# A change to a kernel

A Trainium2 kernel in Tile. Each change is traced through the code before it is run; then its result is given, and at the end why.

## The inputs

From the reference program:

~~~python
D_MODEL = 1024
BATCH = 1
SEQ = 256
DEPTH = 2
N_META = 16
BLOCK = 128
PAD = BLOCK - N_META
ROPE_THETA = 10000.0
NORM_EPS = 1e-6
MASK_VALUE = -1e30
MLA_HEADS = 8
MLA_Q_LORA = 256
MLA_KV_LORA = 128
MLA_NOPE = 64
MLA_ROPE = 32
MLA_V = 64
MLA_QK = MLA_NOPE + MLA_ROPE
SB_HEADS = 8
SB_HEAD_DIM = 64
DIFF_HEADS = 4
DIFF_HEAD_DIM = 64
DIFF_V_DIM = 2 * DIFF_HEAD_DIM
N_BRANCHES = 3
MLA_OUT = MLA_HEADS * MLA_V
SB_OUT = SB_HEADS * SB_HEAD_DIM
DIFF_QK = DIFF_HEADS * 2 * DIFF_HEAD_DIM
DIFF_OUT = DIFF_HEADS * DIFF_V_DIM
BRANCH_WIDTH = MLA_OUT + SB_OUT + DIFF_OUT
D_FF = 4 * D_MODEL
IN_SIZES = (MLA_Q_LORA, MLA_KV_LORA, MLA_ROPE,
            SB_OUT, SB_OUT, SB_OUT,
            DIFF_QK, DIFF_QK, DIFF_OUT,
            N_BRANCHES * D_MODEL)
IN_COLS = sum(IN_SIZES)
MOBA_HEAD_DIM = 128
MOBA_HEADS = D_MODEL // (2 * MOBA_HEAD_DIM)
MOBA_BLOCK = 256
MOBA_TOPK = 3
MOBA_QBLOCK = 32
GLA_DV = 128
GLA_HEADS = D_MODEL // (2 * GLA_DV)
GLA_DK = GLA_DV // 2
def setup_inputs(seed=0):
    out = dict(first_inputs(seed))
    for name, value in second_inputs(seed + 1).items():
        if name != "x":
            out[name + "_2"] = value
    return out
def setup_inputs(seed=0):
    import zlib
    import numpy as np
    out = dict(_drawn_inputs(seed))
    spreads = {}
    factors = {'mla_cq_norm_g': 8.0,
     'mla_ckv_norm_g': 6.136,
     'mla_q_norm_g': 8.0,
     'mla_k_norm_g': 7.693,
     'diff_q_norm_g': 3.447,
     'diff_k_norm_g': 3.57,
     'diff_out_norm_g': 3.11,
     'gate_b': 6.011,
     'rpe_bias_2': 10.772,
     'ev_gk_b_2': 8.0,
     'ev_norm_2': 27.923,
     'od_a_log_2': 3.989,
     'od_norm_2': 34.313}
    for name, (base, spread) in spreads.items():
        noise = np.random.default_rng([zlib.crc32(name.encode()), seed]).standard_normal(out[name].shape)
        drawn = base * np.exp(spread * noise) if base else spread * noise
        out[name] = __import__('jax').numpy.asarray(drawn.astype(out[name].dtype))
    for name, factor in factors.items():
        out[name] = (out[name] * factor).astype(out[name].dtype)
    return out
~~~

## The kernel

This version passes the check below. Parts that the changes do not touch are left out, as marked.

~~~python
import math
from contextlib import ExitStack
from itertools import chain, cycle
import numpy as np
import concourse.bass as bass
import concourse.tile as tile
from concourse import mybir
F32 = mybir.dt.float32
F32R = mybir.dt.float32r
BF16 = mybir.dt.bfloat16
I32 = mybir.dt.int32
AF = mybir.ActivationFunctionType
ALU = mybir.AluOpType
AX = mybir.AxisListType
PSUM = bass.MemoryType.PSUM
MUL, ADD, SUB, MAX = ALU.mult, ALU.add, ALU.subtract, ALU.max
LNEXP, EXPTANH, SILU = "natural_log_exp_and_others", "exp_and_others", "silu_and_others"
TABLED = (AF.Exp, AF.Ln, AF.Tanh, AF.Silu)
D = 1024
KD = 8
T = 272
S = 256
NM = 16
NEG = -1e30
EPS = 1e-6
ALPHA = float(4 ** 0.25)
NX = 28
NF = 4
# ... lines 29 to 34 stand in the diff
    k, m = w.shape
    return w.reshape(k // 128, 128, m // 128, 128).transpose(2, 1, 0, 3)
def colvec(v):
    return v.reshape(-1, 128).T
def constants():
    f = np.float32
    eye = np.eye(128, dtype=f)
    c = {}
    c["ident"] = eye
    k, j = np.meshgrid(np.arange(128), np.arange(128), indexing="ij")
    c["nsuf"] = np.where(k >= j, f(-1), f(0))
    c["nones"] = np.full((128, 128), -1, f)
    c["ones"] = np.ones((128, 128), f)
    c["mcaus"] = np.where(j <= k, f(0), f(NEG))
    c["mstrT"] = np.where(k < j, f(0), f(NEG))
    r64 = np.zeros((128, 128), f)
    for b in range(2):
        for i in range(32):
            r64[b * 64 + 32 + i, b * 64 + i] = -1
# ... lines 54 to 62 left out
    for d, nm in ((32, "32"), (64, "64")):
        half = d // 2
        inv = np.exp(f(-math.log(10000.0)) * (f(2.0) * np.arange(half, dtype=f) / f(d))).astype(f)
# ... lines 66 to 79 left out
    on = np.zeros((128, 240), f)
# ... lines 81 to 88 left out
    sq = np.zeros((128, 10, 8), f)
    for p in range(128):
        for ch in range(4):
            sq[p, ch, 2 * ch + p // 64] = 1
            sq[p, 6 + ch, 2 * ch + p // 64] = 1
        for ch in range(2):
            sq[p, 4 + ch, 4 * ch + p // 32] = 1
    c["selq"] = sq.reshape(128, 80)
# ... lines 97 to 107 left out
def constants2():
# ... lines 109 to 111 left out
    c["ident"] = np.eye(128, dtype=f)
    c["ones"] = np.ones((128, 128), f)
    same = k // 64 == j // 64
# ... lines 115 to 126 left out
    c["iotax"] = np.tile(np.arange(NX, dtype=f), (128, 1))
    c["offx"] = np.tile(64 * (np.arange(NX, dtype=f) + 1), (128, 1))
# ... lines 129 to 139 left out
    same = k // 64 == j // 64
# ... lines 141 to 151 left out
def constants_odd():
# ... lines 153 to 161 left out
    half = np.zeros((128, 128), f)
    half[0:8, :64] = 1
    half[32:40, 64:] = 1
    c["half"] = half
    return c
def masks2():
# ... lines 168 to 170 left out
    c["ident"] = np.eye(128, dtype=f)
# ... lines 172 to 185 left out
SMALL2 = [("ada_b", 96), ("lmg", 16), ("lmb", 16), ("lfg", 16), ("lfb", 16), ("gkb", 2), ("evn", 1),
          ("conv", 96), ("odn", 1), ("alog", 1), ("dtb", 1), ("rb", 128), ("rpe", 4), ("gkw", 256)]
def layout2(f, o):
# ... lines 189 to 194 left out
    d = {
        "ada_b": t2(f["ada_b_2"]), "lmg": t2(f["ln_mix_g_2"]), "lmb": t2(f["ln_mix_b_2"]),
        "lfg": t2(f["ln_ffn_g_2"]), "lfb": t2(f["ln_ffn_b_2"]),
# ... lines 198 to 204 left out
    o["small2"] = np.concatenate([d[n] for n, _ in SMALL2], 1)
# ... lines 206 to 220 left out
    o["router"] = f["moe_router_w_2"].reshape(2, 8, 128, 64).transpose(0, 2, 1, 3)
# ... lines 222 to 229 left out
def prep(i):
# ... lines 231 to 255 left out
    sm = []
    for l in range(2):
# ... lines 258 to 261 left out
        sm += [colvec(f["ln1_g"][l]), colvec(f["mla_cq_norm_g"][l]), colvec(f["mla_ckv_norm_g"][l]),
# ... lines 263 to 266 left out
    o["small"] = np.concatenate(sm, 1)
# ... lines 268 to 273 left out
SM_W = sum(n for _, n in SM_NAMES)
class Prog:
    def __init__(self, tc, ap, dbg=None):
        self.tc, self.nc, self.ap, self.dbg = tc, tc.nc, ap, dbg or {}
        self.cur_set, self.in_set, self.ln, self.affs = None, [], None, 0
# ... lines 279 to 285 left out
    def act(self, out, src, func, **k):
        i = self.nc.scalar.activation(out, src, func, **k).ins
        if func in TABLED and not self.tc.in_control_flow:
            if self.cur_set:
                self.after(i, self.cur_set)
            self.in_set.append(i)
# ... lines 292 to 294 left out
    def act_set(self, name):
        p = self.nc.scalar.preload_act_table_set(name).ins
        for i in self.in_set or ([self.cur_set] if self.cur_set else []):
            self.after(p, i)
        self.cur_set, self.in_set = p, []
    def split(self, hi, lo, src):
        self.act(hi, src, AF.Copy)
        self.nc.vector.tensor_tensor(lo, src, hi.bitcast(F32), op=SUB)
    def wload(self, src, n):
        nc = self.nc
        raw = self.p_wraw.tile([128, 1024], F32, name="wraw")
        nc.sync.dma_start(out=raw[:, :n], in_=src)
# ... lines 307 to 310 left out
    def lin(self, ps, w, xh, xl, nk, first=True, last=True, k0=0):
# ... lines 312 to 315 left out
            self.mm(ps, hi[:, c], xl(k), False, False)
        for k in range(k0, nk):
            self.mm(ps, lo[:, k * 128:(k + 1) * 128], xh(k), False, last and k == nk - 1)
    def rsq(self, out, ps, scale, newton=False, eps=EPS):
        nc = self.nc
        n = [ps.shape[0], ps.shape[1]]
        if not newton:
            self.act(out, ps, AF.Ln, scale=scale, bias=self.eps[:n[0]])
            self.act(out, out, AF.Exp, scale=-0.5)
            return
        v = self.p_tmp.tile([128, T], F32, name="rs_v", tag="t")[:n[0], :n[1]]
        if isinstance(eps, float):
            nc.vector.tensor_scalar(v, ps, scale, eps, op0=MUL, op1=ADD)
        else:
            nc.vector.scalar_tensor_tensor(v, ps, scale, eps, op0=MUL, op1=ADD)
        self.rsqrt(out, v)
    def rsqrt(self, out, v):
        nc = self.nc
# ... lines 334 to 343 stand in the diff
            t = self.pool(ctx, "out", 1).tile([128, KD, S], F32, name="out")
            for k in range(KD):
                self.scaled_by(self.nc.vector, t[:, k], self.x[:, k], gb, k)
                if k % chunk == chunk - 1:
                    eng.dma_start(out=self.ap[name][:, k - chunk + 1:k + 1], in_=t[:, k - chunk + 1:k + 1])
    def dump(self, name):
        if name in self.dbg:
            self.store(name, 8, self.nc.gpsimd)
    def pool(self, ctx, name, bufs, **k):
        return ctx.enter_context(self.tc.tile_pool(name=name, bufs=bufs, reuse_waits="tile", **k))
    def load_consts(self, pool, name, table):
        off, w = pack(table)
        t = pool.tile([128, w], F32, name=name)
        self.nc.scalar.dma_start(out=t, in_=self.ap[name])
        return {n: t[:, o:o + w] for n, (o, w) in off.items()}
    def load_masks(self, pool, tmp, name, table):
        off, w = pack(table)
        raw = tmp.tile([128, 1024], F32, name="wraw")[:, :w]
# ... lines 362 to 365 left out
    def setup(self, ctx):
# ... lines 367 to 373 left out
        t = self.p_res.tile([128, sum(n for _, n in SMALL2)], F32, name="sm2")
# ... lines 375 to 378 left out
    def pools1(self, ctx):
        nc, ap = self.nc, self.ap
        P = lambda *a, **k: self.pool(ctx, *a, **k)
# ... lines 382 to 394 left out
        self.act_set(SILU)
        self.act(self.cb, self.cb, AF.Silu)
        self.act_set(LNEXP)
# ... lines 398 to 402 left out
        sm = self.p_c.tile([128, 2 * SM_W], F32, name="sm")
        nc.scalar.dma_start(out=sm, in_=ap["small"])
        self.c = self.load_consts(self.p_c, "cst", CONST)
        self.sm = []
        off = 0
        for l in range(2):
            d = {}
            for n, w in SM_NAMES:
                d[n] = sm[:, off:off + w]
                off += w
            self.sm.append(d)
        self.identb = self.p_c.tile([128, 128], BF16, name="identb")
        nc.vector.tensor_copy(self.identb, self.c["ident"])
# ... lines 416 to 418 left out
    def scaled(self, g, N):
# ... lines 420 to 427 left out
        for k in range(KD):
            sq = self.p_tmp3.tile([128, T], F32, name="sq")[:, :N]
            self.act(sq, self.xT[:, k, :N], AF.Square)
            self.mm(ss, self.c["ones"], sq, k == 0, k == KD - 1)
# ... lines 432 to 434 left out
    def transpose_v(self, src, heads, dv, groups):
        nc = self.nc
        v = self.p_v.tile([128, 2, 512], F32, name="v")
        for t in range(2):
            ps = self.ps_s.tile([128, 512], F32, name="s")
            for c in range(4):
                nc.tensor.transpose(ps[:, c * 128:(c + 1) * 128], src[:, c, t * 128:(t + 1) * 128], self.c["ident"])
            nc.vector.tensor_copy(v[:, t], ps)
        z = self.meta_bd(src, heads, dv)
# ... lines 444 to 446 left out
        for c in range(4):
            g = c * groups // 4
            nc.tensor.transpose(ps[:n, c * 128:(c + 1) * 128], z[:, c, g * n:(g + 1) * n], self.c["ident"])
        nc.vector.tensor_copy(vm[:n], ps[:n])
        return v, vm
    def meta_bd(self, src, heads, dv):
# ... lines 453 to 456 left out
        for h in range(heads):
            c, r = h // per, (h % per) * dv
            nc.vector.tensor_copy(z[r:r + dv, c, h * NM:(h + 1) * NM], src[r:r + dv, c, S:T])
        return z
    def block1(self, l):
        nc, c, sm = self.nc, self.c, self.sm[l]
        ap = self.ap
        last = l == 1
        N = S if last else T
        one, tmp, tmp3 = self.p_one, self.p_tmp, self.p_tmp3
        hh, hl, ms = self.scaled(sm["ln1"], T)
# ... lines 468 to 484 left out
        def small_norm(raw, ps_list, g, n, dim):
            ss = self.ps_s.tile([128, 512], F32, name="s")[:, :n]
            m = len(ps_list)
            for j, ps in enumerate(ps_list):
                nc.vector.tensor_copy(raw[:, j, :n], ps)
                sq = tmp3.tile([128, T], F32, name="sq")[:, :n]
                self.act(sq, ps, AF.Square)
                self.mm(ss, c["ones"], sq, j == 0, j == m - 1)
# ... lines 493 to 500 left out
        small_norm(cq, [proj("cq", 0, N), proj("cq", 1, N)], sm["cqg"], N, 256)
# ... lines 502 to 505 left out
        small_norm(ckv, [proj("ckv", 0, T)], sm["ckvg"], T, 128)
        self.split(ckh, ckl, ckv)
        tiles = [(0, 128), (128, 128)] + ([] if last else [(256, 16)])
        class Sums:
            def __init__(q, bank, sel0, row, scaled):
                q.row = slice(row, row + 8)
                q.k = bank[q.row, :T]
                q.q = bank[:, 400 + 24 * (row > 0):424 + 24 * (row > 0)]
# ... lines 514 to 516 left out
            def key(q, ps, j, rows=128):
                sq = tmp3.tile([128, T], F32, name="sq")
                self.act(sq[:rows], ps[:rows], AF.Square)
                self.mm(q.k, c["selk"][:rows, j * 8:(j + 1) * 8], sq[:rows], False, False)
            def query(q, ps, j):
                sq = tmp3.tile([128, T], F32, name="sq")[:, :N]
                self.act(sq, ps, AF.Square)
                w = c["selq"][:, (q.sel0 + j) * 8:(q.sel0 + j + 1) * 8]
                for ti, (t0, tn) in enumerate(tiles):
                    self.mm(q.q[:tn, ti * 8:ti * 8 + 8], sq[:, t0:t0 + tn], w, False, False)
# ... lines 527 to 538 left out
            def keys(q, dim):
                rk = tmp.tile([40, T], F32, name="rk", tag="t")[q.row]
                self.rsq(rk, q.k, 1.0 / dim, newton=True, eps=q.eps[1])
                def spread(h, n):
                    ps = self.ps_s.tile([128, 512], F32, name="s")[:, :T]
                    w = 128 // n
                    for i in range(n):
                        self.mm(ps[w * i:w * i + w], c["ident"][q.row, q.row.start + h + i:q.row.start + h + i + 1].to_broadcast([8, w]), rk)
                    return ps
                return spread
        def rope(dst, src, d, n):
            ps = self.ps_s.tile([128, 512], F32, name="s")[:, :n]
            self.mm(ps, c["r%d" % d], src)
            t = tmp3.tile([128, T], F32, name="rt", tag="f")[:, :n]
            nc.vector.tensor_tensor(t, ps, c["sin%d" % d][:, :n], op=MUL)
            if not isinstance(dst, list):
                nc.vector.tensor_tensor(dst, src, c["cos%d" % d][:, :n], op=MUL)
                nc.vector.tensor_tensor(dst, dst, t, op=ADD)
                return
            nc.vector.tensor_tensor(src, src, c["cos%d" % d][:, :n], op=MUL)
            for i, o in enumerate(dst):
                nc.vector.tensor_tensor(o, src[32 * i:32 * i + 32], t[32 * i:32 * i + 32], op=ADD)
        krr = self.p_P.tile([128, T], F32, name="krr", tag="ptm")
        bank = self.ps_q.tile([128, 512], F32, name="k")
        nc.vector.memset(bank[:40, :T], 0.0)
        nc.vector.memset(bank[:, 400:448], 0.0)
        sa = Sums(bank, 0, 0, False)
        sd = Sums(bank, 6, 32, True)
# ... lines 567 to 569 left out
        nc.vector.tensor_scalar(t, t, sm["krg"], None, op0=MUL)
        rope(krr, t, 32, T)
        dq = self.p_qk.tile([128, 4, T], F32, name="dq", tag="q")
        for j in range(4):
# ... lines 574 to 576 left out
            nc.vector.tensor_scalar(t, ps, sm["dqg"], None, op0=MUL)
# ... lines 578 to 581 left out
        for j in range(8):
            ps = self.ps_mm.tile([128, 512], F32, name="mm")[:, :T]
            self.lin(ps, (wu[0][:, j * 128:], wu[1][:, j * 128:]), lambda k: ckh[:, 0], lambda k: ckl[:, 0], 1)
            if j < 4:
                sa.key(ps, j)
                self.act(kn[:, j], ps, AF.Copy, scale=sm["kng"])
# ... lines 588 to 592 left out
        for j in range(6):
# ... lines 594 to 598 left out
            if j < 4:
                for i in range(2):
                    p = slice(64 * i, 64 * i + 64)
                    self.act(qa[:64, 2 * j + i, :N], ps[p], AF.Copy, scale=sm["qng"][p])
            else:
                t = tmp3.tile([128, T], F32, name="pre", tag="f")[:, :N]
                self.act(t, ps, AF.Copy, scale=sm["qrg"])
# ... lines 606 to 621 left out
        def softmax(rq, g, score):
            P, sums = {}, {}
            for ti, (t0, tn) in enumerate(tiles):
                rs4 = rq[:tn, ti, 4 * g:4 * g + 4]
                mx = tmp.tile([128, 4], F32, name="mx")[:tn]
                sums[ti] = s4 = tmp.tile([128, 4], F32, name="sm%d" % ti)[:tn]
# ... lines 628 to 652 left out
        def pv(P, v, g, hg, dv):
# ... lines 654 to 656 left out
            x0 = self.p_P.tile([128, 4, 256], F32, name="pt0")
            xm = self.p_P.tile([64, T], F32, name="ptm")
            ident = c["ident"]
            ps = self.ps_a.tile([128, 512], F32, name="a")
            for j in range(hg):
                nc.tensor.transpose(ps[:, j * 128:(j + 1) * 128], P[0][:, j, 0:128], ident)
            nc.vector.tensor_copy(x1[:, :hg].rearrange("p a b -> p (a b)"), ps[:, :hg * 128])
            for i in range(hg // 2):
                ps = self.ps_a.tile([128, 512], F32, name="a")
                for j in range(4):
                    nc.tensor.transpose(ps[:, j * 128:(j + 1) * 128], P[j % 2][:, i * 2 + j // 2, 128:256], ident)
                self.act(x0[:, i * 2:i * 2 + 2].rearrange("p a b -> p (a b)"), ps, AF.Copy)
            ps = self.ps_a.tile([128, 512], F32, name="a")[:, :T]
            for ti, (t0, tn) in enumerate(tiles):
                src = P[ti][:, 0:hg] if ti == 2 else P[ti][:, 0:hg, S:T]
                m = tmp.tile([128, 64], F32, name="pmeta")[:tn, :hm]
                nc.vector.tensor_copy(m.rearrange("p (h k) -> p h k", h=hg), src)
                nc.tensor.transpose(ps[:hm, t0:t0 + tn], m, ident[:tn, :tn])
            nc.vector.tensor_copy(xm[:hm, :N], ps[:hm, :N])
            for ch in range(2 * g, 2 * g + 2):
                o = self.ps_a.tile([128, 512], F32, name="a")[:, :N]
                for h in range(hg * g, hg * g + hg):
# ... lines 679 to 683 left out
                    self.mm(o[r:r + dv, 0:256], vt[:, 1, cs], x0[:, h - hg * g], False, False)
                    self.mm(o[r:r + dv, 0:128], vt[:, 0, cs], x1[:, h - hg * g], False, True)
                yield ch, o
        def attn_mla():
            def score(ps, h, t0, tn, k0, kn_, start, stop):
                self.mm(ps, qa[:, h, t0:t0 + tn], ka[:, h, k0:k0 + kn_], start, stop)
            for g in range(2):
# ... lines 691 to 695 left out
                if not last:
# ... lines 697 to 699 left out
        def attn_diff():
            def score(ps, m, t0, tn, k0, kn_, start, stop):
                self.mm(ps, dq[:, m // 2, t0:t0 + tn], self.kpad[:, m, k0:k0 + kn_], start, stop)
            for g in range(2):
                P, r = softmax(rqd, g, score)
                for ti in range(len(tiles)):
                    tn = tiles[ti][1]
# ... lines 707 to 715 left out
                for ch, o in pv(P, v_c, g, 2, 128):
                    s2 = tmp3.tile([128, T], F32, name="sq")[:, :N]
                    self.act(s2, o, AF.Square)
# ... lines 719 to 727 left out
        nc.vector.tensor_scalar(ngb, sm["gb"], -1.0, None, op0=MUL)
        acc = one.tile([128, KD, T], F32, name="acc", tag="qa")
# ... lines 730 to 740 left out
        def merge(b):
            g1 = gate(b, 0)
            for m in range(8):
# ... lines 744 to 749 left out
                dst = g if b else acc[:, m, :N]
                nc.vector.tensor_tensor(dst, g, ps, op=MUL)
                if b:
                    nc.gpsimd.tensor_tensor(acc[:, m, :N], acc[:, m, :N], g, op=ADD)
        dk = self.p_P.tile([128, 4, T], F32, name="dk", tag="dk")
        for j in range(4):
# ... lines 756 to 758 left out
            self.act(t, ps, AF.Copy, scale=sm["dkg"])
# ... lines 760 to 773 left out
        for j in range(2):
            nc.vector.tensor_tensor(pr[:, j:j + 1], sm["lam"][:64, 2 * j:2 * j + 1], sm["lam"][:64, 2 * j + 1:2 * j + 2], op=MUL)
# ... lines 776 to 783 left out
        nc.vector.tensor_scalar(dog, sm["dog"], 1.0 - lam_init, None, op0=MUL)
        attn_diff()
        sq = self.p_qk.tile([128, 4, T], F32, name="sbq", tag="q")
        for j in range(4):
            nc.vector.scalar_tensor_tensor(sq[:, j, :N], proj("sbq", j, N), 0.125, rs[:, :N], op0=MUL, op1=MUL)
# ... lines 789 to 805 left out
        for j in range(4):
            self.mm(zm, kbd[:, j], sq[:, j, :N], j == 0, j == 3 and last)
        if not last:
# ... lines 809 to 819 left out
        for h in range(8):
            j = h // 2
            z = self.ps_a.tile([128, 512], F32, name="a")[:, :384]
            self.mm(z[:, 0:128], sk[:, h, 0:128], sq[:, j, 0:128], True, False)
            self.mm(z[:, 0:128], self.identb, self.mb["mstrT"], False, False)
            self.mm(z[:, 128:384], sk[:, h, 128:256], sq[:, j, 0:256], False, False)
# ... lines 826 to 850 left out
        for m in range(8):
            self.act(mh[:, m, :N], acc[:, m, :N], AF.Copy, scale=-1.0)
            nc.vector.scalar_tensor_tensor(ml[:, m, :N], acc[:, m, :N], -1.0, mh[:, m, :N].bitcast(F32), op0=MUL, op1=SUB)
# ... lines 854 to 858 left out
        hh, hl, ms = self.scaled(sm["ln2"], N)
        nc.vector.reciprocal(ms, ms)
        ada = self.ada(l)
        for f0, fn in ((0, 12), (12, 12), (24, 8)):
            fh = one.tile([128, 12, T], F32R, name="fh", tag="outh")
            fl = one.tile([128, 12, T], F32R, name="fl", tag="outl")
            for m in range(fn):
# ... lines 866 to 873 left out
                next(ada, None)
            for m in range(8):
# ... lines 876 to 884 left out
                next(ada, None)
# ... lines 886 to 897 left out
    def pools2(self, ctx, nw, name, table):
        P = lambda *a, **k: self.pool(ctx, *a, **k)
# ... lines 900 to 906 left out
        consts = self.load_consts(self.p_one, name, table)
# ... lines 908 to 910 left out
    def affine(self, mul, add=None):
# ... lines 912 to 925 left out
        for o, i in zip((g, b), self.ln):
            if isinstance(mul, float):
                v.tensor_scalar(o, i, mul, None, op0=MUL)
            else:
                v.tensor_tensor(o, i, mul, op=MUL)
        if add is not None:
            v.tensor_tensor(b, b, add, op=ADD)
        return g, b
    def scaled_by(self, eng, out, src, gb, k):
        eng.tensor_scalar(out, src, gb[0][:, k:k + 1], gb[1][:, k:k + 1], op0=MUL, op1=ADD)
    def router(self, l):
        nc, m = self.nc, self.modT[l]
        self.gb2 = self.affine(m[:, 32:40], m[:, 24:32])
        rw = self.rw[:, l]
        ra = self.p_one.tile([128, KD, 64], F32, name="rwa", tag=self.cst)
        nc.vector.tensor_tensor(ra, rw, self.gb2[0][:, :, None].to_broadcast([128, KD, 64]), op=MUL)
        ps = self.ps_s.tile([128, 512], F32, name="s")[:, :64]
        for k in range(KD):
            self.mm(ps, self.gb2[1][:, k:k + 1].to_broadcast([128, 128]), rw[:, k], k == 0, k == KD - 1)
# ... lines 945 to 951 stand in the diff
            self.mm(ps, ones, t[:, k], k == 0, k == KD - 1)
# ... lines 953 to 962 stand in the diff
        if router:
            lg = bank()
            for j in range(2):
                for k in range(KD):
                    self.mm(lg[:, j * 64:j * 64 + 64], t[:, k, toks[j]], router[0][:, k], k == 0, k == KD - 1)
        self.rsq(rs, ss, 1.0 / D, newton=True, eps=1e-5)
        if router:
            for j in range(2):
                self.mm(lg[:, 128 + j:129 + j], rs[0:1, toks[j]], ones[0:1, 0:1])
            rc = self.p_c2.tile([128, 2], F32, name="rc")
            nc.vector.tensor_copy(rc, lg[:, 128:130])
            self.lg = self.p_c2.tile([128, 2, 64], F32, name="lg")
            for j in range(2):
                nc.vector.scalar_tensor_tensor(self.lg[:, j], lg[:, j * 64:j * 64 + 64], rc[:, j:j + 1], router[1],
                                               op0=MUL, op1=ADD)
        for k in range(0, KD, 2):
            nc.vector.tensor_tensor(self.x[:, k:k + 2], t[:, k:k + 2], rs[:, None, :].to_broadcast([128, 2, S]), op=MUL)
        self.ln = (g, b)
# ... lines 981 to 983 left out
    def mixer_in(self, l):
# ... lines 985 to 988 left out
        for k in range(KD):
            h = self.p_tmp3.tile([128, T], F32, name="hf", tag="f")[:, :S]
            for dst, src in self.halves():
                self.scaled_by(nc.vector, h[:, dst], self.x[:, k, src], gb, k)
            self.split(hh[:, k], hl[:, k], h)
        def proj(src):
            w = self.wload(src.rearrange("p k c -> p (k c)"), 1024)
# ... lines 996 to 999 left out
    def mixer_out(self, l, w, oh, ol):
# ... lines 1001 to 1003 left out
        for k in range(KD):
            for dst, src in self.halves():
                self.scaled_by(nc.gpsimd, t[:, k, dst], self.x[:, k, src], gb, k)
# ... lines 1007 to 1009 left out
        router = self.router(l)
        head = []
        for m in range(2):
            wt = self.wload(w[m].rearrange("p k c -> p (k c)"), 1024)
            ps = self.ps_mm.tile([128, 512], F32, name="mm")[:, :S]
            self.lin(ps, wt, lambda k: oh[:, k], lambda k: ol[:, k], 4, last=False)
            head.append((ps, wt))
        for m in range(8):
            if m < 2:
                ps, wt = head[m]
# ... lines 1020 to 1024 left out
        self.layer_norm(t, g, b, lambda: self.ps_s.tile([128, 512], F32, name="s")[:, :S], router=router)
    def gated_norm(self, o, w, gate, oh, ol):
        nc = self.nc
        sq = self.p_tmp3.tile([128, T], F32, name="sq")[:, :S]
        self.act(sq, o, AF.Square)
        ss = self.ps_s.tile([128, 512], F32, name="s")[:, :S]
        self.mm(ss, self.c2["ones"], sq)
        rs = self.p_tmp.tile([128, T], F32, name="gnr", tag="t")[:, :S]
        self.rsq(rs, ss, 1.0 / 128)
        of = self.p_tmp3.tile([128, T], F32, name="of", tag="f")[:, :S]
        nc.vector.scalar_tensor_tensor(of, o, w, rs, op0=MUL, op1=MUL)
        nc.vector.tensor_tensor(of, of, gate, op=MUL)
        self.split(oh, ol, of)
    def mixer_even(self, l):
        nc, ap, c, sm = self.nc, self.ap, self.c2, self.sm2
        with ExitStack() as ctx:
            ce = self.pools2(ctx, 3, "cste", CONSTE)
            P = lambda *a, **k: self.pool(ctx, *a, **k)
# ... lines 1043 to 1048 left out
            ident = c["ident"]
            ps = A()[:4, :384]
            self.mm(ps, sm["rpe"][:32], ce["rpeoh"][:32])
# ... lines 1052 to 1063 left out
            self.act_set(SILU)
            for j in range(4):
                self.act(silu[:, j], proj(W[20 + j]), AF.Silu)
            self.act_set(LNEXP)
# ... lines 1068 to 1078 left out
            def values(base):
# ... lines 1080 to 1083 left out
                for t in range(2):
                    ps = A()
                    for j in range(4):
                        nc.tensor.transpose(ps[:, j * 128:(j + 1) * 128], vT[:, j, t * 128:(t + 1) * 128], ident)
# ... lines 1088 to 1091 left out
            for j in range(2):
                self.mm(ps[:, j * S:(j + 1) * S], sm["gkw"][:16, j * 128:(j + 1) * 128], glr)
            u = one.tile([128, 2, S], F32, name="u")
            for j in range(2):
                self.act(u[:, j], ps[:, j * S:(j + 1) * S], AF.Identity, bias=sm["gkb"][:, j:j + 1])
# ... lines 1097 to 1103 left out
            for t in range(2):
                for j in range(2):
                    nc.tensor.transpose(ps[:, t * S + j * 128:t * S + (j + 1) * 128], u[:, j, t * 128:(t + 1) * 128], ident)
# ... lines 1107 to 1128 left out
            for t in range(2):
                for j in range(2):
                    nc.tensor.transpose(ps[:, t * S + j * 128:t * S + (j + 1) * 128], gk[:, j, t * 128:(t + 1) * 128], ident)
# ... lines 1132 to 1134 left out
            for t in range(2):
# ... lines 1136 to 1142 left out
                at.append(a)
# ... lines 1144 to 1160 left out
            for h in range(4):
# ... lines 1162 to 1166 left out
                self.gated_norm(o, sm["evn"], silu[:, h], oh[:, 4 + h], ol[:, 4 + h])
# ... lines 1168 to 1172 left out
            for h in range(4):
# ... lines 1174 to 1189 left out
                nc.tensor.transpose(ps[:, 0:128], Pt[0], ident)
                nc.tensor.transpose(ps[:, 128:256], Pt[1][:, 0:128], ident)
                nc.tensor.transpose(ps[:, 256:384], Pt[1][:, 128:256], ident)
# ... lines 1193 to 1200 left out
    def mixer_odd(self, l):
        nc, ap, c, sm, mb = self.nc, self.ap, self.c2, self.sm2, self.mb2
        v = nc.vector
        with ExitStack() as ctx:
            co = self.pools2(ctx, 3, "csto", CONSTO)
            P = lambda *a, **k: self.pool(ctx, *a, **k)
# ... lines 1207 to 1214 left out
            ident = c["ident"]
# ... lines 1216 to 1222 left out
            self.act(br[32:40], ps[32:40], AF.Identity, bias=sm["dtb"][32:40])
# ... lines 1224 to 1227 left out
            self.act(ea[32:40], sm["alog"][32:40], AF.Exp)
# ... lines 1229 to 1232 left out
            self.act_set(EXPTANH)
            lb, gn, gc, ek, beta, bge = (til(n, [128, 2, 8]) for n in ("lb", "gn", "gc", "ek", "beta", "bge"))
            ps = A()[:, :32]
            for t in range(2):
                nc.tensor.transpose(ps[:, t * 8:t * 8 + 8], lr[:8, toks(t)], ident[:8, :8])
                nc.tensor.transpose(ps[:, 16 + t * 8:24 + t * 8], gl[:, toks(t)], ident[:8, :8])
# ... lines 1239 to 1256 left out
            for t in range(2):
                nc.tensor.transpose(rows[:, toks(t)], gc[:, t], ident)
            gcr = one.tile([8, S], F32, name="gcr", tag="br")
            v.tensor_copy(gcr, rows)
            R = [til("R%d" % t, [128, 8, 64]) for t in range(2)]
            for t in range(2):
                nc.gpsimd.memset(R[t], 0.0)
                for i in range(2):
                    B8 = [8, 8, 64]
                    v.scalar_tensor_tensor(R[t][32 * i:32 * i + 8], rows[:, None, t * 128 + 64 * i:t * 128 + 64 * i + 64].to_broadcast(B8),
                                           -1.0, ident[:8, :8, None].to_broadcast(B8), op0=MUL, op1=MUL)
            identr = til("identr", [128, 16], F32R)
            v.tensor_copy(identr, ident[:, :16])
# ... lines 1270 to 1283 left out
            def inverse(t):
# ... lines 1285 to 1287 left out
                self.mm(ps, co["half"], f2(R[t]))
# ... lines 1289 to 1330 left out
            for g in both:
                next(g)
            def conv(j):
# ... lines 1334 to 1338 left out
                w = sm["conv"][:, 4 * j:4 * j + 4]
# ... lines 1340 to 1343 left out
            def silu2(dst, a):
                th = tmp3.tile([128, T], F32, name="th", tag="sq")[:, :S]
                self.act(th, a, AF.Tanh, scale=0.5)
                v.scalar_tensor_tensor(dst, th, 1.0, a, op0=ADD, op1=MUL)
            def square(ss, x, h):
                sq = tmp3.tile([128, T], F32, name="sq")[:, :S]
                self.act(sq, x, AF.Square)
                self.mm(ss, c["selrow"][:, 15 - h:23 - h], sq, h == 0, h == 7)
# ... lines 1352 to 1360 left out
            self.act_set(LNEXP)
            unit(ss)
            self.act_set(EXPTANH)
# ... lines 1364 to 1366 left out
            def filler():
# ... lines 1368 to 1371 left out
                self.act_set(LNEXP)
                unit(ssq)
                self.act_set(EXPTANH)
# ... lines 1375 to 1401 left out
            for i in range(7):
                for g in both:
                    next(g)
                    next(fill)
                if i in (2, 4):
                    next(fill)
            kbg, kend, vb = (til(n, [128, 2, 8, 128]) for n in ("kbg", "kend", "vb"))
            v.tensor_scalar(f2(beta), f2(beta), 0.5, None, op0=MUL)
            for t in range(2):
                for g in range(2):
# ... lines 1412 to 1414 left out
                    for j in range(4):
                        nc.tensor.transpose(ps[:, j * 128:(j + 1) * 128], kT[:, 4 * g + j, toks(t)], ident)
# ... lines 1417 to 1421 left out
                    for j in range(4):
                        nc.tensor.transpose(ps[:, j * 128:(j + 1) * 128], vT[:, 4 * g + j, toks(t)], ident)
# ... lines 1424 to 1426 left out
            for t in range(2):
                pc = [A(), A()]
                for h in range(8):
                    self.mm64([(pc[i][:, hs(h)], kbg[r, t, h], X8[r, t, h]) for i, (_, r) in enumerate(hc[:2])])
# ... lines 1431 to 1441 left out
            v.tensor_scalar(hodn, sm["odn"], 0.5, None, op0=MUL)
            def norm(t, g):
                gs = slice(4 * g, 4 * g + 4)
                o = oT[:, gs, toks(t)]
                sq = p_i.tile([128, 4, 128], F32, name="gsq", tag="iC")
                self.act(sq, o, AF.Square)
                ps = A()
                self.mm(ps, c["ones"], f2(sq))
# ... lines 1450 to 1466 left out
            for g, hs4 in quad:
# ... lines 1468 to 1474 left out
                if g == 0:
                    next(fill)
# ... lines 1477 to 1481 left out
                next(fill)
            pst = [A() for _ in range(4)]
            for g, hs4 in quad:
                for j, h in hs4:
                    self.mm64([(pst[2 * g + i][:, cs(j, 128)], kend[r, 0, h], wv[r, 0, h]) for i, (_, r) in enumerate(hc[:2])],
                              start=j == 0, stop=False)
                v.tensor_copy(f2(st[0][:, 4 * g:4 * g + 4]), pst[2 * g])
            for i in range(1, 3):
# ... lines 1490 to 1499 left out
                next(fill)
            norms = [[norm(t, g) for g in range(2)] for t in range(2)]
            for t in range(2):
                ch = [(i, *rows(2 * t + i)[1:], slice(t * 128 + 64 * i, t * 128 + 64 * i + 64)) for i in range(2)]
                for g, hs4 in quad:
# ... lines 1505 to 1521 left out
                    next(norms[t][g])
                    if t + g < 2:
                        next(fill)
                    if t == 0 and g == 0:
                        next(norms[0][0])
                    elif t and g == 0:
                        self.act_set(LNEXP)
                        (n00, n01), (n10, n11) = norms
                        for n in (n01, n00, n01):
                            next(n)
            for n in (n00, n10, n10, n10, n01, n11, n11, n11):
                next(n)
            self.mixer_out(l, ap["od_out"], oh, ol)
    def moe(self, l):
        nc, ap, c, sm = self.nc, self.ap, self.c2, self.sm2
        ident, m = c["ident"], self.modT[l]
        with ExitStack() as ctx:
            P = lambda *a, **k: self.pool(ctx, *a, **k)
            one, p_d, p_h, p_x, p_o, p_r = P("mone", 1), P("dd", 2), P("hh", 2), P("xg", 2), P("acc", 1), P("rt", 1)
            self.p_ew = P("ew", 1)
            self.slots = chain((NW - 3, NW - 2, *range(6), NW - 1, *range(6, NW - 3)), cycle(range(NW)))
# ... lines 1543 to 1547 left out
            bank = lambda: ps_y.tile([128, 512], F32, name="y")
            self.act_set(SILU)
            shared = self.eload([ap["sh"][l]], (0, 1))[0]
            ahead = [self.eload([ap["moe"][l, j] for j in range(2)])]
            shared += self.eload([ap["sh"][l]], (2,))[0]
            ahead += [self.eload([ap["moe"][l, e + j] for j in range(2)]) for e in range(2, NF, 2)]
            acc = p_o.tile([128, KD, S], F32, name="acc")
            hNh = one.tile([128, 2, D], F32R, name="hNh")
            hNl = one.tile([128, 2, D], F32R, name="hNl")
            h2 = p_x.tile([128, KD, S], F32, name="xg")
# ... lines 1558 to 1563 left out
            R = {}
            route = self.route(l, self.lg, p_r, A, R)
            next(route)
            for t in range(2):
                for g in range(2):
                    ps = bank()
                    for j in range(4):
                        nc.tensor.transpose(ps[:, j * 128:(j + 1) * 128], h2[:, 4 * g + j, t * 128:(t + 1) * 128], ident)
# ... lines 1572 to 1574 left out
            for k in range(KD):
                self.scaled_by(nc.gpsimd, acc[:, k], self.x[:, k], gb, k)
            self.g2 = m[:, 40:48]
            s = []
            def up(j):
                u = ps_u.tile([128, 512], F32, name="u")
                for i in range(2):
                    o = i * 256 + j * 128
                    for k in range(KD):
                        self.mm(u[:, i * S:(i + 1) * S], shared[k // 4][:, k % 4 * 512 + o:k % 4 * 512 + o + 128], h2[:, k],
                                k == 0, k == KD - 1)
                s.append(p_h.tile([128, S], F32, name="sd%d" % j, bufs=1))
                self.act(s[j], u[:, 0:S], AF.Silu)
                nc.vector.tensor_tensor(s[j], s[j], u[:, S:2 * S], op=MUL)
            up(0)
            def down(half):
                for q in (2 * half, 2 * half + 1):
                    o = A()
                    for i in range(2):
                        cs = (2 * q + i) * 128
                        for k in range(2):
                            self.mm(o[:, i * S:(i + 1) * S], shared[2][:, k * 1024 + cs:k * 1024 + cs + 128], s[k], k == 0, k == 1)
                    self.combine(acc, q, o)
# ... lines 1598 to 1604 stand in the diff
            self.nc.vector.scalar_tensor_tensor(acc[:, k], o[:, i * S:(i + 1) * S], self.g2[:, k:k + 1], acc[:, k],
                                                op0=MUL, op1=ADD)
    def eload(self, srcs, parts=(0, 1, 2)):
        ws = [[] for _ in srcs]
        for i in parts:
            for w, src in zip(ws, srcs):
                t = self.p_ew.tile([128, 2048], F32, name="ew", tag="ew%d" % next(self.slots))
                self.last_load = self.nc.sync.dma_start(out=t, in_=src[:, 2048 * i:2048 * i + 2048]).ins
                w.append(t)
        return ws
    def route(self, l, lg, p, A, R):
        nc, c, sm, mb = self.nc, self.c2, self.sm2, self.mb2
        v = nc.vector
        ident = c["ident"]
        til = lambda name, shape, dt=F32: p.tile(shape, dt, name=name)
        sc, sel = til("sc", [128, 2, 64]), til("sel", [128, 2, 64])
        f2 = lambda a: a.rearrange("p a b -> p (a b)")
        self.act(f2(sc), f2(lg), AF.Tanh, scale=0.5)
        v.tensor_scalar(f2(sc), f2(sc), 0.5, 0.5, op0=MUL, op1=ADD)
        v.tensor_tensor(sel, sc, sm["rb"][:, 64 * l:64 * l + 64][:, None, :].to_broadcast([128, 2, 64]), op=ADD)
# ... lines 1625 to 1651 left out
        ws = til("ws", [128, 2])
        v.tensor_reduce(ws, W, AX.X, ADD)
        v.tensor_scalar(ws, ws, 1e-20, None, op0=ADD)
        v.reciprocal(ws, ws)
        for t in range(2):
            v.tensor_scalar(W[:, t], W[:, t], ws[:, t:t + 1], 2.5, op0=MUL, op1=MUL)
# ... lines 1658 to 1666 left out
        for t in range(2):
            ts = slice(t * 128, (t + 1) * 128)
            nc.tensor.transpose(ps[:, ts], pp[:, t], ident)
            nc.tensor.transpose(pw[:, ts], W[:, t], ident)
# ... lines 1671 to 1674 left out
        R.update(pp=pp, ppb=ppb, WT=WT)
# ... lines 1676 to 1696 left out
        R.update(pps=pps, Rm=Rm, Rb=Rb, ids=ids)
# ... lines 1698 to 1710 left out
        st, en, Sx = til("st", [64, 1]), til("en", [64, 1]), til("Sx", [64, NX])
# ... lines 1712 to 1718 left out
        ps = A()[:, :2 * NX]
        for t in range(2):
            self.mm(ps[:, t * NX:(t + 1) * NX], po[:, t * 128:(t + 1) * 128], Sx)
        ppx = til("ppx", [128, 2, NX])
        v.tensor_tensor(ppx, ps.rearrange("p (a b) -> p a b", a=2), c["offx"][:, None, :].to_broadcast([128, 2, NX]), op=SUB)
        ps = A()
        self.mm(ps[:NX, 0:S], Sx, po)
        self.mm(ps[:NX, S:2 * S], Sx, WT)
        ppxT, WTx = til("ppxT", [NX, S]), til("WTx", [NX, S])
        v.tensor_scalar(ppxT, ps[:NX, 0:S], c["offxp"][:NX], None, op0=SUB)
        v.tensor_copy(WTx, ps[:NX, S:2 * S])
        ps = A()[:1, :32]
        self.mm(ps[:, 0:NX], c["ecol"][:64, 0:1], Sx)
        self.mm(ps[:, NX:NX + 1], c["ecol"][:64, 1:2], n)
        idx = til("idx", [1, 32], I32)
        v.tensor_copy(idx[:, :NX + 1], ps[:, :NX + 1])
        R.update(ppx=ppx, ppxT=ppxT, WTx=WTx, idx=idx)
        yield
    def experts(self, l, R, route, acc, hNh, hNl, ahead, pools, up, down):
        nc, ap, c = self.nc, self.ap, self.c2
        ident = c["ident"]
# ... lines 1740 to 1757 stand in the diff
                    k = 2 * g + i
                    for t in range(2):
                        for part in (hNh, hNl):
                            self.mm(ps[:, i * w:(i + 1) * w], part[:, t, k * 128:(k + 1) * 128],
                                    Dm[:, t].rearrange("p a b -> p (a b)"), t == 0 and part is hNh, t == 1 and part is hNl)
                dst = xg[:, 2 * g:2 * g + 2, :w]
                src = ps[:, :2 * w].rearrange("p (a b) -> p a b", a=2)
                if g % 2:
                    nc.vector.tensor_copy(dst, src)
                else:
                    self.act(dst, src, AF.Copy)
            return xg
        def block(xg, x0, ws, sel, places, weights, last=None):
            n = len(ws)
            m = 128 // n
            bc = ps_b.tile([128, 512], F32, name="b")
            for j, (sp, sw) in enumerate(sel):
                o = slice(m * j, m * j + m)
# ... lines 1776 to 1784 left out
            for k in range(KD):
                for j in range(n):
                    self.mm(u[m * j:m * j + m], xg[:, k, x0 + m * j:x0 + m * j + m],
                            ws[j][k // 4][:, (k % 4) * 512:(k % 4 + 1) * 512], k == 0, k == KD - 1)
# ... lines 1789 to 1791 left out
            if last:
                last(0)
            tp = ps_b.tile([128, 512], F32, name="b")[:, :256]
            for k in range(2):
                nc.tensor.transpose(tp[:, k * 128:(k + 1) * 128], s[:, k * 128:(k + 1) * 128], ident)
            hT = p_h.tile([128, 2, 128], F32, name="hT")
            self.act(hT.rearrange("p a b -> p (a b)"), tp, AF.Copy)
            if last:
                last(1)
            yy = []
            for q in range(2):
                yh = p_y.tile([128, 512], F32R, name="yh%d" % q)
                yl = p_y.tile([128, 512], F32R, name="yl%d" % q)
                yy.append((yh, yl))
                y = ps_y.tile([128, 512], F32, name="y")
                for k in range(2):
                    for j in range(n):
                        o = k * 1024 + q * 512
                        self.mm(y[m * j:m * j + m], hT[:, k, m * j:m * j + m], ws[j][2][:, o:o + 512], k == 0, k == 1)
                self.split(yh, yl, y)
            def finish(half):
                for q in (2 * half, 2 * half + 1):
                    o = ps_c.tile([128, 512], F32, name="o")
                    yh, yl = yy[half]
                    for i in range(2):
                        cs = slice((2 * q + i) % 4 * 128, ((2 * q + i) % 4 + 1) * 128)
                        self.mm(o[:, i * S:(i + 1) * S], yh[:, cs], C, True, False)
                        self.mm(o[:, i * S:(i + 1) * S], yl[:, cs], C, False, True)
                    self.combine(acc, q, o)
            return finish
        b, p, q = NF, NF + NB, NF + NB + NP
        two = [[(r, r + 1), (r + 2, r + 3)] for r in range(p, q, 4)]
        four = [[tuple(range(r, r + 4)), tuple(range(r + 4, r + 8))] for r in range(q, 64, 8)]
        groups = [[(r, r + 1), (r + 2, r + 3)] for r in range(0, NF, 4)]
        groups += [four[0], [(b,), (b + 1,)], four[1], [(b + 2,), (b + 3,)], four[2], two[0], two[1], four[3], two[2], four[4], two[3]]
# ... lines 1827 to 1832 stand in the diff
                ws = ahead.pop(0) if ahead else self.eload([dynamic(R["ids"], r) for r in u])
                if n in (0, 4):
                    next(route)
                def between(half, i=i, j=j, n=n, end=last):
                    if end:
                        end(half)
                    if n == 0 and half == 0:
                        up(1)
                    if n == 2:
                        down(half)
                    if half and j and i + 1 < len(groups):
# ... lines 1844 to 1862 stand in the diff
            self.setup(ctx)
            self.xT = self.p_res.tile([128, KD, T], F32, name="xT")
            self.x = self.xT[:, :, :S]
            ph = self.dbg.get("phases", "1aemom")
            self.rot = "1" in ph
            if "1" in ph:
                with ExitStack() as c1:
                    self.pools1(c1)
                    for l in range(2):
                        self.block1(l)
            else:
                nc.sync.dma_start(out=self.x, in_=ap["xin"])
            with ExitStack() as c2:
                self.p_c2 = self.pool(c2, "c2", 1)
                self.c2 = self.load_consts(self.p_c2, "cst2", CONST2)
                with ExitStack() as c3:
                    self.mb2 = self.load_masks(self.p_c2, self.pool(c3, "mtmp", 1), "masks2", MASKS2)
                self.identb2 = self.mb2["ident"]
                self.rw = self.p_c2.tile([128, 2, KD, 64], F32, name="rw")
                for l in range(2):
                    nc.scalar.dma_start(out=self.rw[:, l], in_=ap["router"][l])
# ... lines 1884 to 1908 left out
~~~

## The check

Each version is built for the chip and then run in the instruction-level simulator with its race detector on. The run must end, and the outputs must be finite and agree with the reference within bounds. A version can fail by a data race, a semaphore race, a deadlock, NaN or inf, wrong values, a read of memory that it has not written, or a refusal by the build. The simulator fills memory that was never written with NaN and refuses most reads of bytes that still belong to an earlier tile. Tile gives a tile its slot at its first write; tiles of one tag take their slots in the order in which the code first writes them, while other ready work may be reordered; a deadlock over slots is found when the kernel is built. The race detector takes semaphore waits and drains, with what follows from them, as order. Queue order serves between TensorE's matmuls and transposes, except in the row-tile case below; on another engine it does not order a compute instruction's write after an earlier compute instruction's read, whatever the distance. It also counts as data races, when nothing orders them, two engines on one PSUM bank and 32-partition quadrant, reads included; two matmuls from different row tiles of one tiling mode into one bank and quadrant; and two Pool instructions in which different Q7 cores both read or both write the same 16 partitions, the cores being counted from each operand's start partition. A wait on an engine's compute instruction covers its earlier compute instructions. Most reads of SBUF or PSUM bytes last written under another tensor's name are refused, padding included.

## Change 1, to the kernel above

~~~diff
--- before.py
+++ after.py
@@ -29,6 +29,7 @@
 NW = 14
 NB = 4
 NP = 16
+MORE = 6
 def _cols(a):
     return np.ascontiguousarray(a)
 def tchunks(w):
@@ -334,10 +335,9 @@
         y = self.p_tmp.tile([128, T], F32, name="rs_y", tag="t")[:v.shape[0], :v.shape[1]]
         self.act(y, v, AF.Ln)
         self.act(y, y, AF.Exp, scale=-0.5)
-        nc.vector.tensor_tensor(v, v, y, op=MUL)
-        nc.vector.tensor_tensor(v, v, y, op=MUL)
-        nc.vector.tensor_scalar(v, v, -0.5, 1.5, op0=MUL, op1=ADD)
-        nc.vector.tensor_tensor(out, y, v, op=MUL)
+        self.act(out, y, AF.Square)
+        nc.vector.scalar_tensor_tensor(v, v, -0.5, out, op0=MUL, op1=MUL)
+        nc.vector.scalar_tensor_tensor(out, v, 1.5, y, op0=ADD, op1=MUL)
     def store(self, name, chunk, eng):
         gb = self.affine(1.0)
         with ExitStack() as ctx:
@@ -945,7 +945,7 @@
         rb = self.p_c2.tile([128, 64], F32, name="rbias")
         nc.vector.tensor_copy(rb, ps)
         return ra, rb
-    def layer_norm(self, t, g, b, bank, table=False, router=None):
+    def layer_norm(self, t, g, b, bank, router=None):
         nc, ones = self.nc, self.c2["ones"]
         ps, ss = bank(), bank()
         for k in range(KD):
@@ -953,10 +953,7 @@
         for k in range(KD):
             nc.vector.scalar_tensor_tensor(t[:, k], ps, -1.0 / D, t[:, k], op0=MUL, op1=ADD)
             sq = self.p_tmp3.tile([128, T], F32, name="sq")[:, :S]
-            i = nc.scalar.activation(sq, t[:, k], AF.Square).ins
-            if table and k == 0:
-                self.in_set.append(i)
-                self.act_set(LNEXP)
+            self.act(sq, t[:, k], AF.Square)
             self.mm(ss, ones, sq, k == 0, k == KD - 1)
         rs = self.p_tmp.tile([128, T], F32, name="lnr", tag="t")[:, :S]
         toks = [slice(0, 128), slice(128, 256)]
@@ -1598,7 +1595,8 @@
             self.experts(l, R, route, acc, hNh, hNl, ahead, (p_x, p_d, p_h, p_y, ps_u, ps_b, ps_y, ps_c), up, down)
             cy.close()
             self.p_tmp, self.p_tmp3 = P("tmp", 3), P("tmp3", 3)
-            self.layer_norm(acc, sm["lfg"][:, 8 * l:8 * l + 8], sm["lfb"][:, 8 * l:8 * l + 8], lambda: bank()[:, :S], True)
+            self.act_set(LNEXP)
+            self.layer_norm(acc, sm["lfg"][:, 8 * l:8 * l + 8], sm["lfb"][:, 8 * l:8 * l + 8], lambda: bank()[:, :S])
     def combine(self, acc, q, o):
         for i in range(2):
             k = 2 * q + i
@@ -1740,18 +1738,18 @@
         p_x, p_d, p_h, p_y, ps_u, ps_b, ps_y, ps_c = pools
         def dynamic(ids, r):
             with ExitStack() as c1:
-                if not self.tc.in_control_flow:
+                if self.last_load and not self.tc.in_control_flow:
                     c1.enter_context(self.tc.issue_after(self.last_load))
                 e = nc.sync.value_load(ids[0:1, r:r + 1], min_val=0, max_val=63)
             return ap["moe"][l, bass.ds(e, 1)].rearrange("a p c -> p (a c)")
-        def gather(col, cap):
+        def gather(col, cap, xg=None):
             n = col.shape[2]
             w = n * cap
             Dm = p_d.tile([128, 2, 256], F32R, name="D")[:, :, :w].rearrange("p t (n s) -> p t n s", n=n)
             B = [128, 2, n, cap]
             nc.vector.tensor_tensor(Dm, c["iota1"][:, None, None, :cap].to_broadcast(B), col[:, :, :, None].to_broadcast(B),
                                     op=ALU.is_equal)
-            xg = p_x.tile([128, KD, 256], F32, name="xg")
+            xg = xg or p_x.tile([128, KD, 256], F32, name="xg")
             for g in range(4):
                 ps = ps_c.tile([128, 512], F32, name="o")
                 for i in range(2):
@@ -1827,6 +1825,15 @@
         first = (self.identb2[:64], ident[:64])
         pair = lambda a, i: [tuple(x[:, r:r + 1] for x in (first if r < NF else (R["Rb"], R["Rm"]))) for r in a[i]]
         gathered = lambda g: gather(R["pp" if g[0][0] < NF else "pps"][:, :, g[0][0]:g[-1][-1] + 1], 128 // len(g[0]))
+        def more(x0, xg):
+            if x0 < NX:
+                with self.tc.If(total > x0):
+                    gather(R["ppx"][:, :, x0:x0 + 2], 64, xg)
+                    ws = self.eload([dynamic(R["idx"], x0 + j) for j in range(2)])
+                    end = block(xg, 0, ws, [(ident[:NX, x0 + j:x0 + j + 1],) * 2 for j in range(2)], R["ppxT"], R["WTx"])
+                    for half in range(2):
+                        end(half)
+                    more(x0 + 2, xg)
         xs, last, n = [gathered(groups[0])], None, 0
         for i, g in enumerate(groups):
             for j, u in enumerate(g):
@@ -1844,19 +1851,15 @@
                         xs.append(gathered(groups[i + 1]))
                 last = block(xs[i], 128 * j, ws, pair(g, j), R["ppb"], R["WT"], between)
                 n += 1
+            if i == MORE:
+                for half in range(2):
+                    last(half)
+                last = None
+                total = nc.values_load(R["idx"][0:1, NX:NX + 1], min_val=0, max_val=NX)
+                more(0, xs[i])
+                self.last_load = None
         for half in range(2):
             last(half)
-        def more(x0):
-            if x0 < NX:
-                with self.tc.If(total > x0):
-                    xg = gather(R["ppx"][:, :, x0:x0 + 2], 64)
-                    ws = self.eload([dynamic(R["idx"], x0 + j) for j in range(2)])
-                    end = block(xg, 0, ws, [(ident[:NX, x0 + j:x0 + j + 1],) * 2 for j in range(2)], R["ppxT"], R["WTx"])
-                    for half in range(2):
-                        end(half)
-                    more(x0 + 2)
-        total = nc.values_load(R["idx"][0:1, NX:NX + 1], min_val=0, max_val=NX)
-        more(0)
     def run(self):
         nc, ap = self.nc, self.ap
         with ExitStack() as ctx:
~~~

### Trace

1. Hunks in order.
 - `MORE = 6`: a group index.
 - `rsqrt`: three `tensor_tensor` and one `tensor_scalar` become one ScalarE Square into `out` and two `scalar_tensor_tensor`. Tiles: `v`, `y` (tag "t") and the caller's `out`.
 - `layer_norm`: loses `table`; its Square goes through `self.act`.
 - `moe`: `self.act_set(LNEXP)` stands before `layer_norm`.
 - `dynamic`: `issue_after` only if `self.last_load` is set.
 - `gather`: optional `xg`, so no new "xg" slot when one is given.
 - `more`: moved above the loop, takes `xg`, and is called after group 6; `last` and `last_load` become None there.

2. `rsqrt` arithmetic. Before: v·y·y, then ·(-0.5)+1.5, then times y. After: out = y², v = (v·-0.5)·out, out = (v+1.5)·y. The value is the same up to rounding. Could `out` be `v` or `y`? In `rsq`, `v` is its own "rs_v" tile and `y` its own "rs_y" tile, so with `rsq` as caller there is no alias. Direct callers of `rsqrt` are in lines left out.

3. Slots of tag "t". In `layer_norm`, `rs` ("lnr"), `v` and `y` share the tag with 3 buffers in `moe`. First writes were v, y, out, and they are still v, y, out: the Square comes after both writes of y. All three were live at the last multiply before, and are now. No slot cycle arises.

4. Operands of the new instructions, caller `layer_norm`: `rs`, `v` and `y` are [128, 256] from partition 0. Legal.

5. Operands, caller `Sums.keys`: `rk = tmp.tile([40, T], F32, name="rk", tag="t")[q.row]` and `self.rsq(rk, q.k, 1.0 / dim, newton=True, eps=q.eps[1])`. `q.row = slice(row, row + 8)`.
 - `sa = Sums(bank, 0, 0, False)`: rows 0-7. `rk`, `v` and `y` all start at partition 0.
 - `sd = Sums(bank, 6, 32, True)`: rows 32-39. `q.k` is `bank[32:40, :T]` and `rk` is partitions 32-39.
 - In `rsq`, n = [8, 272], and `v = ...[:n[0], :n[1]]` is partitions 0-7. `y` is `[:v.shape[0]]`, also 0-7.

6. Each instruction for `sd`.
 - Square: `out` at 32, one input at 0. The input and output start in different quadrants; `self.act(qa[:64, ...], ps[p], ...)` with p = 64..128 shows another such shift, and one input raises no pairing question.
 - `nc.vector.scalar_tensor_tensor(v, v, -0.5, out, op0=MUL, op1=MUL)`: in0 = `v`, SBUF, partition 0; in1 = `out`, SBUF, partition 32.
 - `scalar_tensor_tensor(out, v, 1.5, y)`: both inputs at 0, output at 32.

 Did the old form pair inputs so? The old lines read `v, y`, then `v` alone, then `y, v`: every pair started at 0, and only the last output sat at 32. So the pairing 0 against 32 is new.

7. Is that pairing legal? The Trainium skill's VectorE page says that the compiler back end compares the start partitions of the SBUF inputs of a `scalar_tensor_tensor`, among other instructions, and refuses the kernel when they differ (NCC_IBIR297). The -0.5 is an immediate, so its exemption for a pointer scalar in PSUM does not apply. Tile orders later Vector instructions behind such an instruction to avoid the hang, which removes the hang but not that refusal. Other two-input lines of the kernel keep the bases equal: `src[32 * i:32 * i + 32], t[32 * i:32 * i + 32]` in `rope`. The call of `sd.keys` itself is in lines left out, but `rk` is 40 rows high and sliced by `q.row`, which only a row-32 user needs. Finding: a refused operand pair, if the build applies the back end's test.

8. `layer_norm` and the tables. Square is not in `TABLED`, so `self.act` adds no set edge for it. Is LNEXP loaded before a Silu inside the `If`? Acts inside control flow are not put in `in_set`. Groups 7 to 11 now follow the `If`, their Silus enter `in_set`, and `act_set(LNEXP)` is ordered after them; Tile treats the `If` as a unit. The Ln in `rsq` is ordered after the new set. Closed. The other call passes `router=router` by keyword, so removing `table` shifts nothing.

9. Groups. NF=4, NB=4, NP=16 give b=4, p=8, q=24: `two` has 4 groups, `four` has 5, and `groups` has 12. Index 6 is `two[0]`, [(8, 9), (10, 11)]. Each group has two units, so n = 14 after group 6. `next(route)` ran at n = 0 and 4, the same trips as before, and `R["idx"]`, `R["ppx"]` are set by then as they were for the old tail.

10. "xg" slots (2 buffers). During group 6, j=1, half=1, `gathered(groups[7])` was appended, so xs[6] and xs[7] hold both slots. Would a new "xg" in `more` block? It takes none: `more(0, xs[i])` writes xs[6], width 2·64 = 128 of 256, after both blocks of group 6 were traced. Tile orders those writes after the reads. xs[7] is untouched and is read at i=7. `xg = xg or ...` evaluates a tile's truth; nothing printed makes it false.

11. `last` and `last_load`. Both halves of group 6 are combined before the `If`; `last = None` makes `end` None at i=7, j=0, and `if end` skips. From j=1 on `end` is set, and the final loop finishes group 11. Inside the `If`, `eload` sets `last_load` to an instruction of the conditional block; it is reset to None, so the first `dynamic` afterwards takes no edge and the next one takes a load of the new block. Closed.

12. Weight slots. `more` draws 14 levels × 2 experts × 3 parts = 84 tags = 6·14, so the `cycle(range(14))` phase after it is unchanged. `total` is assigned before `more` is called, so the closure reads a bound name.

13. Weighing. The moved overflow path closes at each place. The one access that does not close is in0 at partition 0 with in1 at partition 32 in `rsqrt` for `sd`; it is met at build, before any run, on every schedule. What remains open is whether this build runs that back-end test. The forecast is a refusal by the build.

Verdict before the run: the build refuses it (chance of passing: 27 in 100).

### Result

The version passed the check.

## Why change 1 passed

A near version deadlocked:

~~~text
DeadlockException: Deadlock detected!
Tile xg_16730 (needed by I-16727, BassTileConditionalBlock from kernel.py::1830) is waiting for a slot of tag 'xg' (without tag= or offset=, a tile's tag is its name) of pool 'xg' (bufs=2); only 1 of that tag's slots is held (by xg_16620), but this control-flow block can't start until as many are free as its body uses.
If the tiles on a line above must be live at the same time, raise bufs= for their tag or give some of them another tag.
  line 1913, in kernel: with tile.TileContext(nc) as tc:
~~~

From that version to this one:

~~~diff
--- before.py
+++ after.py
@@ -1743,5 +1743,5 @@
                 e = nc.sync.value_load(ids[0:1, r:r + 1], min_val=0, max_val=63)
             return ap["moe"][l, bass.ds(e, 1)].rearrange("a p c -> p (a c)")
-        def gather(col, cap):
+        def gather(col, cap, xg=None):
             n = col.shape[2]
             w = n * cap
@@ -1750,5 +1750,5 @@
             nc.vector.tensor_tensor(Dm, c["iota1"][:, None, None, :cap].to_broadcast(B), col[:, :, :, None].to_broadcast(B),
                                     op=ALU.is_equal)
-            xg = p_x.tile([128, KD, 256], F32, name="xg")
+            xg = xg or p_x.tile([128, KD, 256], F32, name="xg")
             for g in range(4):
                 ps = ps_c.tile([128, 512], F32, name="o")
@@ -1826,16 +1826,13 @@
         pair = lambda a, i: [tuple(x[:, r:r + 1] for x in (first if r < NF else (R["Rb"], R["Rm"]))) for r in a[i]]
         gathered = lambda g: gather(R["pp" if g[0][0] < NF else "pps"][:, :, g[0][0]:g[-1][-1] + 1], 128 // len(g[0]))
-        def more(x0, ws):
+        def more(x0, xg):
             if x0 < NX:
                 with self.tc.If(total > x0):
-                    xg = gather(R["ppx"][:, :, x0:x0 + 2], 64)
-                    srcs = [dynamic(R["idx"], x0 + j) for j in range(2)]
-                    for w, src in zip(ws, srcs):
-                        for i in range(3):
-                            nc.sync.dma_start(out=w[i], in_=src[:, 2048 * i:2048 * i + 2048])
+                    gather(R["ppx"][:, :, x0:x0 + 2], 64, xg)
+                    ws = self.eload([dynamic(R["idx"], x0 + j) for j in range(2)])
                     end = block(xg, 0, ws, [(ident[:NX, x0 + j:x0 + j + 1],) * 2 for j in range(2)], R["ppxT"], R["WTx"])
                     for half in range(2):
                         end(half)
-                    more(x0 + 2, ws)
+                    more(x0 + 2, xg)
         xs, last, n = [gathered(groups[0])], None, 0
         for i, g in enumerate(groups):
@@ -1860,8 +1857,5 @@
                 last = None
                 total = nc.values_load(R["idx"][0:1, NX:NX + 1], min_val=0, max_val=NX)
-                head = [next(self.slots) for _ in range(6)]
-                self.slots = chain(head, self.slots)
-                tiles = [self.p_ew.tile([128, 2048], F32, name="ew", tag="ew%d" % r) for r in head]
-                more(0, (tiles[:3], tiles[3:]))
+                more(0, xs[i])
                 self.last_load = None
         for half in range(2):
~~~

The likeliest break is the overflow `If` placed between group 6 and group 7. In group 6's second unit, `xs.append(gathered(groups[i + 1]))` has already written group 7's gather tile, which `block` reads only after the `If`. Pool "xg" has two slots.

The near version ran `xg = gather(R["ppx"][:, :, x0:x0 + 2], 64)` inside the block, so its body, 14 nested levels deep, took tiles of tag `xg`. The message points to the deciding rule: a control-flow block cannot start until, for each tag, as many slots as its body uses are free or already held by the body's own tiles. It names one slot held, by `xg_16620`. That holder is likely group 7's tile, whose readers come after the block, so the two wait on each other.

Here `more(0, xs[i])` and `gather(..., 64, xg)` reuse group 6's tile, and `xg = xg or p_x.tile(...)` then allocates none. Both blocks of group 6, its readers, come earlier in the code, and each level writes 2·64 = 128 of 256 columns.

The body does take `ew` slots through `eload`. Earlier weights are all used by groups 0 to 6, and group 7's are loaded after the block, so no later reader holds one.

On a chip. No chip run of this version is shown, and a pass in the simulator leaves that open.

The trace in hindsight. The forecast in step 13 went wrong. From step 7's conditional finding it made a refusal out of `nc.vector.scalar_tensor_tensor(v, v, -0.5, out, op0=MUL, op1=MUL)`, with `v` at partition 0 and, for `sd`, `out` at 32. The pairing itself follows from `rk ... [q.row]` and `[:n[0], :n[1]]`. What was assumed is that the check's build applies the compiler back end's NCC_IBIR297 test; step 13 admitted this was open and still forecast on it.

Tile accepts such an instruction and makes the later Vector instructions that can hang with it wait, as step 7 itself noted. That was a reason to expect the build to go through. The VectorE page of the skill does state the refusal, and the run shows none. The passing version has the pairing wherever `sd.keys` is called, in lines left out.

Step 10 reached the right place and closed it rightly, but did not say that a block must have all its slots before it starts. The counts in steps 9 and 12 hold. Step 11 miscounts: `self.eload([dynamic(R["ids"], r) for r in u])` makes both `dynamic` calls of group 7's first unit, (12, 13), before `eload` sets `last_load` again, so the first two calls after the reset take no edge, not only the first. The version passed all the same.

To carry over. When a conditional block is moved ahead of later work in Tile, count the slots its body allocates per tag against tiles already written whose readers come after it. Do not turn a back-end refusal on a skill page into a certain build failure without a sign that the check's build applies that test.
